# A change to a kernel

A Trainium2 kernel in raw Bass. Each change is traced through the code before it is run; then its result is given, and at the end why.

## The inputs

From the reference program:

~~~python
D_MODEL = 1024
BATCH = 1
SEQ = 512
DEPTH = 1
CHUNK = 64
SB_BLOCK = 128
SB_HEADS = 8
SB_HEAD_DIM = 64
SB_WIDTH = SB_HEADS * SB_HEAD_DIM
RET_HEADS = 8
RET_QK_DIM = 64
RET_V_DIM = 128
RET_QK_WIDTH = RET_HEADS * RET_QK_DIM
RET_V_WIDTH = RET_HEADS * RET_V_DIM
IN_COLS = 3 * SB_WIDTH + 2 * RET_QK_WIDTH + 2 * RET_V_WIDTH
N_BRANCHES = 2
ROPE_BASE = 10000.0
N_GROUPS = 4
EXPERTS_PER_GROUP = 4
N_EXPERTS = N_GROUPS * EXPERTS_PER_GROUP
TOP_K_IN_GROUP = 2
D_FF_EXPERT = 512
EPS = 1e-6
HEAD_DIM = 64
MIX_WIDTH = D_MODEL
N_HEADS_A = (MIX_WIDTH // 2) // HEAD_DIM
N_HEADS_B = (MIX_WIDTH // 2) // HEAD_DIM
D_NOPE = HEAD_DIM
D_ROPE = HEAD_DIM // 2
KV_RANK = 2 * HEAD_DIM
V_DIM = HEAD_DIM
IDX_HEADS = 8
IDX_DIM = HEAD_DIM
TOPK_MAX = 256
Q_BLOCK = 128
DILATED_PATTERNS = ((128, 1), (512, 4), (2048, 16))
CROSS_HEADS = 4
CROSS_HEAD_DIM = D_MODEL // CROSS_HEADS
MEM_TOKENS = 256
D_FF = 4 * D_MODEL
ROPE_THETA = 10000.0
NORM_EPS = 1e-6
_drawn_inputs = setup_inputs
def setup_inputs(seed=0):
    out = dict(first_inputs(seed))
    for name, value in second_inputs(seed + 1).items():
        if name != "x":
            out[name + "_2"] = value
    return out
def setup_inputs(seed=0):
    import zlib
    import numpy as np
    out = dict(_drawn_inputs(seed))
    spreads = {}
    factors = {'b_gate': 3.686,
     'ret_norm_g': 3.066,
     'b_group_router': 3.861,
     'b_expert_router': 4.508,
     'norm_mix_g_2': 3.004,
     'kv_norm_g_2': 8.0,
     'norm_cross_g_2': 8.0,
     'norm_mem_g_2': 8.0,
     'norm_mlp_g_2': 9.664,
     'norm_final_g_2': 7.425}
    for name, (base, spread) in spreads.items():
        noise = np.random.default_rng([zlib.crc32(name.encode()), seed]).standard_normal(out[name].shape)
        drawn = base * np.exp(spread * noise) if base else spread * noise
        out[name] = __import__('jax').numpy.asarray(drawn.astype(out[name].dtype))
    for name, factor in factors.items():
        out[name] = (out[name] * factor).astype(out[name].dtype)
    return out
~~~

## The kernel

This version passes the check below. Parts that the changes do not touch are left out, as marked.

~~~python
import numpy as np
import concourse.bass as bass
from concourse import mybir
F32 = mybir.dt.float32
FR = mybir.dt.float32r
I32 = mybir.dt.int32
U32 = mybir.dt.uint32
ACT = mybir.ActivationFunctionType
ALU = mybir.AluOpType
AX = mybir.AxisListType
P = 128
D = 1024
S = 512
KT = D // P
TB = S // P
HEADS = 8
HD = 64
RV = 128
NG, NE = 4, 16
# ... lines 20 to 33 left out
SEG = {512: 0, 384: 512, 128: 896, 256: 1024}
# ... lines 35 to 59 left out
def build(nc, d, stop=None):
    BASE = 16512
    def at(name, kb, shape, dt=F32):
        return nc.alloc_sbuf_tensor_at(name, shape, dt, offset=BASE + int(kb * 1024))
# ... lines 64 to 79 left out
    before = at("before", 130, [P, P])
# ... lines 81 to 87 left out
    psum = nc.alloc_psum_tensor("psum", [P, 8, 512], F32)
    flat = psum[:, :, :].rearrange("p b n -> p (b n)")
    raw_landed = [sem(f"raw_landed{b}") for b in range(RING)]
    hi_ready = sem("hi_ready")
    lo_ready = sem("lo_ready")
    tile_done = sem("tile_done")
    bank_free = sem("bank_free")
    consts_landed = sem("consts_landed")
    def load_chunk(sp, c, i=0):
# ... lines 97 to 101 left out
    def split_hi(act, c, tiles_before, i=0, ti=0):
# ... lines 103 to 107 left out
        act.activation(w_hi[c % RING][:, :], raw[c % RING][:, :], ACT.Copy).then_inc(hi_ready, 1)
# ... lines 109 to 125 left out
    def dense_sync(sp, name, after=None):
        n, k = turns(name)
        c0 = FIRST_CHUNK[name]
        def body(i):
            for b in range(k):
                load_chunk(sp, c0 + 4 + b, i)
                if after:
                    after(b)
        loop(sp, n, body)
    def dense_pool(pool, name, after=None, between=None):
        n, k = turns(name)
        c0 = FIRST_CHUNK[name]
        def body(i):
            for b in range(k):
                if after:
                    after(pool, i, b)
                split_lo(pool, c0 + 2 + b, i)
        if between:
            body(0)
            between()
            body(1)
        else:
            loop(pool, n, body)
    def dense_act(act, name, evac=None, between=None):
        n, k = turns(name)
        c0, t0, per = FIRST_CHUNK[name], FIRST_TILE[name], per_chunk(name)
        if evac and t0:
            act.wait_ge(bank_free, t0 + 4)
        def body(i):
            for b in range(k):
                for m in range(per if evac else 0):
                    j = per * b + m
                    act.wait_ge(tile_done, t0 + 1 + j + k * per * i)
                    act.wait_ge(consts_landed, N_CONSTS)
                    evac(act, i, j, (t0 + j) % 4)
                split_hi(act, c0 + 2 + b, t0 + per * (b + 1), i, k * per * i)
        if between:
            body(0)
            between()
            body(1)
        else:
            loop(act, n, body)
# ... lines 168 to 180 left out
    def dense_pe(pe, name, ah, al, n_tok=S, kts=KT, token_major=False, between=None,
# ... lines 182 to 184 left out
        def body(i):
            for b in range(k):
# ... lines 187 to 190 left out
                for m in range(per):
                    j = per * b + m
                    bank = (t0 + j) % 4
# ... lines 194 to 212 left out
    n_squared, n_added, n_summed, n_rooted, n_inverted, n_scaled, n_high, n_low = (
        sem("norm_" + x) for x in ("squared", "added", "summed", "rooted", "inverted", "scaled", "high", "low"))
    norms = {"sums": 0, "all": 0, "split": 0}
    class Norm:
# ... lines 217 to 256 left out
        def square(self, act, kt):
            if kt >= 2:
                act.wait_ge(n_added, (KT - 1) * self.u + kt - 1)
            act.activation(self.sq[kt % 2][:, :], self.x[:, kt, :], ACT.Square).then_inc(n_squared, 1)
# ... lines 261 to 264 left out
        def act_split(self, act):
            if self.hi is not None:
                for kt in range(KT):
                    act.wait_ge(n_scaled, KT * self.a + kt + 1)
                    act.activation(self.hi[:, kt, :], self.y[kt % 3][:, :], ACT.Copy).then_inc(n_high, 1)
# ... lines 270 to 283 left out
        def vector_invert(self, dve):
            dve.wait_ge(n_rooted, self.u + 1)
            dve.reciprocal(self.rstd[:, :], self.rms[:, :]).then_inc(n_inverted, 1)
# ... lines 287 to 311 left out
    def link(dve, ins):
        steps["dve"] += 1
        ins.then_inc(dve_step, 1)
# ... lines 315 to 344 left out
    fills = sem("fills")
    with nc.Block() as block:
# ... lines 347 to 360 left out
        def _(pool):
            pool.memset(ones[:, :], 1.0).then_inc(fills, 1)
            pool.memset(neg_ones[:, :], -1.0).then_inc(fills, 1)
# ... lines 364 to 372 left out
        def _(act):
# ... lines 374 to 378 left out
            dense_act(act, "sb_q", lambda e, i, j, bank: e.activation(
                sb_q[:, j, :], psum[:, bank, :], ACT.Copy, scale=HD ** -0.5).then_inc(bank_free, 1))
            dense_act(act, "sb_k", lambda e, i, j, bank: e.activation(
                sb_k[:, j, :], psum[:, bank, :], ACT.Copy).then_inc(bank_free, 1))
            dense_act(act, "sb_v", lambda e, i, j, bank: e.activation(
                sb_v[:, j % 4, 256 * (j // 4):256 * (j // 4) + 256], psum[:, bank, 0:256], ACT.Copy)
                .then_inc(bank_free, 1))
        @block.tensor
        def _(pe):
            pe.wait_ge(fills, 2)
# ... lines 389 to 394 left out
    Z = [flat[:, 1536 * b:1536 * b + SPAN] for b in range(2)]
# ... lines 396 to 401 left out
    with nc.Block() as block:
        @block.tensor
        def _(pe):
            pe.wait_ge(bank_free, FIRST_TILE["gate_sb"] + 4)
            def scores(h):
                r = HD * (h % 2)
                if h >= 2:
                    pe.wait_ge(w_done, h - 1)
                for j in range(TB):
                    o, n = span(j)
                    mm = pe.matmul(Z[h % 2][:, o:o + n], sb_k[r:r + HD, h // 2, j * P:(j + 1) * P],
                                   sb_q[r:r + HD, h // 2, j * P:S], start=(j != 3), stop=True, skip_group_check=True)
                mm.then_inc(z_done, 1)
            def logs(h):
                pe.wait_ge(lm_done, h + 1)
                for j in range(TB):
                    o, n = span(j)
                    mm = pe.matmul(Z[h % 2][:, o:o + n], neg_tri[:, :], za[h % 2][:, o:o + n],
                                   start=False, stop=True, skip_group_check=True)
                    for j2 in range(j + 1, TB):
                        o2, n2 = span(j2)
                        mm = pe.matmul(Z[h % 2][:, o + n - n2:o + n], neg_ones[:, :], za[h % 2][:, o2:o2 + n2],
                                       start=False, stop=True, skip_group_check=True)
                mm.then_inc(c_done, 1)
            def values(h):
                r = HD * (h % 2)
# ... lines 428 to 430 left out
                for j in range(TB):
                    o, n = span(j)
                    mm = pe.matmul(psum[r:r + HD, 6 + h // 2 % 2, S - n:S], sb_v[:, j, h * HD:(h + 1) * HD],
                                   zw[h % 2][:, o:o + n], start=(j == 0), stop=(j == TB - 1), skip_group_check=True)
# ... lines 435 to 459 left out
        def _(act):
# ... lines 461 to 474 left out
            def high(p):
                act.wait_ge(y_done, 2 * p + 2)
                act.activation(y_hi[:, p, :], psum[:, 6 + p % 2, :], ACT.Copy).then_inc(y_high, 1)
# ... lines 478 to 487 left out
        def _(pool):
            def mask(buf, done):
                for j in range(TB):
                    o, _ = span(j)
                    ins = pool.affine_select(out=buf[:, o:o + P], in_=buf[:, o:o + P], compare_op=ALU.is_gt, fill=0.0,
                                             base=0, pattern=[[1, P]], channel_multiplier=-1)
                ins.then_inc(done, 1)
# ... lines 495 to 503 left out
    ret_q = at("ret_q", 144, [P, 4, S])
    ret_k = at("ret_k", 152, [P, 4, S])
    ret_v = at("ret_v", 160, [P, TB, D])
    rotated, moved = sem("rotated"), [sem(f"rotated_moved{b}") for b in range(2)]
    rot_counts = {"rotated": 0, "moved": [0, 0]}
    class Rotary:
# ... lines 510 to 523 stand in the diff
                eng.wait_ge(*self.free[v])
        def vector(self, dve, name, pairs, narrow=False):
            dve.wait_ge(bank_free, FIRST_TILE[name] + 4)
            for q in range(pairs):
                u = self.first[name] + q
# ... lines 529 to 532 left out
                if u >= 2:
                    dve.wait_ge(*self.free[u - 2])
                if narrow:
                    dve.tensor_tensor(t[0][:, :], a, cos32[:, :], ALU.mult).then_inc(bank_free, 1)
                    dve.tensor_tensor(t[1][:, :], b, sin32[:, :], ALU.mult).then_inc(bank_free, 1)
                else:
                    dve.tensor_tensor(t[0][:, :], a, cos64[:, :], ALU.mult)
# ... lines 540 to 553 stand in the diff
            for h in range(heads):
                for half in range(2):
# ... lines 556 to 562 stand in the diff
            to = {"ret_q": ret_q, "ret_k": ret_k}.get(name)
            dense_sync(sp, name, after=to and (lambda b: rot1.move(sp, name, to, b)))
    def gate_gpsimd(pool):
        for name in names3:
            dense_pool(pool, name, after=(lambda e, i, b: rot1.pool(e, name, b)) if name in rot1.first else None)
    def gate_scalar(act):
        dense_act(act, "gate_sb", lambda e, i, j, bank: e.activation(
            gate[:, bass.ds(4 * i + j, 1), :], psum[:, bank:bank + 1, :], ACT.Sigmoid,
            bias=cols[:, bass.ds(4 * i + j + COLS["bgate"], 1)]).then_inc(bank_free, 1))
        for name in ("sb_out", "ret_q", "ret_k"):
            dense_act(act, name)
        dense_act(act, "ret_v", lambda e, i, j, bank: e.activation(
            ret_v[:, j % 4, bass.ds(512 * i + 256 * (j // 4), 256)], psum[:, bank, 0:256], ACT.Copy)
            .then_inc(bank_free, 1))
    def gate_vector(dve):
        def gated(e, i, j, bank):
            e.wait_ge(tile_done, FIRST_TILE["sb_out"] + j + 1)
            e.tensor_tensor(mix[:, j, :], psum[:, bank, :], gate[:, j, :], ALU.mult).then_inc(bank_free, 1)
        dve.wait_ge(bank_free, FIRST_TILE["sb_out"] + 4)
        dense_vector(dve, "sb_out", gated)
        rot1.vector(dve, "ret_q", 2)
        rot1.vector(dve, "ret_k", 2)
    def gate_tensor(pe):
        dense_pe(pe, "gate_sb", x_hi, x_lo)
        dense_pe(pe, "sb_out", y_hi, y_lo, kts=4)
        dense_pe(pe, "ret_q", x_hi, x_lo)
        dense_pe(pe, "ret_k", x_hi, x_lo)
# ... lines 590 to 593 left out
    rq = [[at(f"ret_{n}{b}", 96 + 2 * k + 8 * b, [P, S]) for b in range(2)] for k, n in enumerate(("sq", "rms", "rstd"))]
# ... lines 595 to 605 left out
    def retention_tensor(pe):
        rot1.wait(pe, "ret_k", 1)
        pe.wait_ge(bank_free, FIRST_TILE["ret_g"] + 4)
        def scores(h):
            r = HD * (h % 2)
            if h >= 2:
                pe.wait_ge(rp_done, h - 1)
            for j in range(TB):
                o, n = span(j)
                mm = pe.matmul(Z[h % 2][:, o:o + n], ret_k[r:r + HD, h // 2, j * P:(j + 1) * P],
                               ret_q[r:r + HD, h // 2, j * P:S], start=(j != 3), stop=True, skip_group_check=True)
            mm.then_inc(rs_done, 1)
        def values(h):
# ... lines 619 to 621 left out
            for j in range(TB):
                o, n = span(j)
                mm = pe.matmul(psum[:, 6 + h % 2, S - n:S], ret_v[:, j, h * RV:(h + 1) * RV],
                               prod[h % 2][:, o:o + n], start=(j == 0), stop=(j == TB - 1), skip_group_check=True)
# ... lines 626 to 638 left out
    def retention_vector(dve):
        def decayed(h):
# ... lines 641 to 644 left out
            for j in range(TB):
                o, n = span(j)
                ins = dve.tensor_tensor(prod[h % 2][:, o:o + n], Z[h % 2][:, o:o + n], dec[h % 2][:, 0:n], ALU.mult)
            ins.then_inc(rp_done, 1)
# ... lines 649 to 660 left out
    def retention_scalar(act):
        for h in range(HEADS + 1):
            if h < HEADS:
                act.wait_ge(rv_done, h + 1)
                act.activation(ret_y[:, h, :], psum[:, 6 + h % 2, :], ACT.Copy).then_inc(rc_done, 1)
# ... lines 666 to 684 left out
    norm_mem = Norm("norm_mem", mem, "mem", 184, n_tok=MEM, hi=m_high, lo=m_low, bank=7, rstd_kb=140, y_kb=141)
# ... lines 686 to 689 left out
    def mix_sync(sp):
        sp.wait_ge(rv_done, HEADS)
        sp.dma_start(mem[:, :, :], d["mem"]).then_inc(mem_landed, 16)
        for name in names5:
            dense_sync(sp, name)
    def mix_gpsimd(pool):
        for name in names5:
            dense_pool(pool, name)
    def mix_scalar(act):
        t0, c0 = FIRST_TILE["ret_g"], FIRST_CHUNK["ret_g"]
        norm_mem.act_sum(act, lambda e, kt: e.wait_ge(mem_landed, 16), root=False)
        def high(t):
            act.wait_ge(g_mul, t + 1)
            act.activation(y_hi[:, t, :], g_tmp[t % 4][:, :], ACT.Copy).then_inc(g_hi, 1)
# ... lines 704 to 719 left out
        for t in range(KT):
            act.wait_ge(m_add, t + 1)
            act.activation(x_hi[:, t, :], mix[:, t, :], ACT.Copy).then_inc(m_hi, 1)
# ... lines 723 to 822 left out
    both = small("both", [P, TB, NE])
# ... lines 824 to 854 left out
    with nc.Block() as block:
        @block.sync
        def _(sp):
            for t, n in ((w_router, "w_router"), (b_router, "b_router"), (ranks, "ranks"), (dest, "dest"), (empty, "empty")):
                sp.dma_start(t[tuple([slice(None)] * len(t.shape))], d[n]).then_inc(r_in, 16)
# ... lines 860 to 872 left out
        def _(pe):
# ... lines 874 to 881 left out
            def rows(q):
# ... lines 883 to 906 left out
        def _(act):
            def rows(q):
# ... lines 909 to 919 left out
            dense_act(act, "k_mem", lambda e, i, j, bank: e.activation(
                kc_out[:, 4 * i + j, :], psum[:, bank, 0:MEM], ACT.Copy).then_inc(bank_free, 1), between=lambda: [rows(1), rows(2)])
# ... lines 922 to 931 left out
        def _(dve):
# ... lines 933 to 951 left out
            for q in range(TB):
                ins = dve.tensor_tensor(ml4[:, q], ml4[:, q], wide(gpen[:, q, :], [P, NG, 4], 2), ALU.add)
# ... lines 954 to 960 left out
            for k in range(2):
                ins = dve.tensor_tensor(pick[:, k], eoh[:, k], wide(ranks[:, NG + NE:NG + 2 * NE], [P, TB, NE], 1), ALU.mult)
            link(dve, ins)
            for k in range(2):
                ins = dve.tensor_reduce(eid[:, k, :], pick[:, k], AX.X, ALU.add)
            link(dve, ins)
            dve.wait_ge(rank_done, 1)
            for k in range(2):
                ins = dve.tensor_tensor(pick[:, k], psum[:, 6, 0:TB * NE].rearrange("p (q e) -> p q e", e=NE),
                                        eoh[:, k], ALU.mult)
            link(dve, ins)
            for k in range(2):
                ins = dve.tensor_reduce(rank[:, k, :], pick[:, k], AX.X, ALU.add)
# ... lines 974 to 1040 left out
    with nc.Block() as block:
# ... lines 1042 to 1147 left out
        def _(act):
            def rows_t(n, b):
                act.wait_ge(tr[0], 2 * n + b + 1)
                act.activation(xt[b][:, 0:4, :].rearrange("p k n -> p (k n)"), psum[:, 6, :], ACT.Copy)\
                   .then_inc(tr_ev[0], 1)
            def body(n, i, r):
# ... lines 1154 to 1156 left out
                for b in range(2):
                    for half in range(2):
# ... lines 1159 to 1165 left out
                        act.activation(yo[b][:, half * 512:half * 512 + 512], psum[:, 4 + half, :], ACT.Copy)\
# ... lines 1167 to 1189 left out
    ys1, ys2, yt_done, yt_added = (sem("moe_sum_" + n) for n in ("first", "both", "transposed", "added"))
    hg = [at(f"h_gained{b}", 192 + 4 * b, [P, KT, P]) for b in range(2)]
    esq = [at(f"end_sq{b}", 48 + 4 * b, [P, KT, P]) for b in range(2)]
    r2, erms, esum = (at(f"end_{n}", 56 + 2 * i, [P, S]) for i, n in enumerate(("rstd2", "rms", "mean")))
# ... lines 1194 to 1199 left out
    norm3.rstd = r12
    with nc.Block() as block:
# ... lines 1202 to 1265 left out
        def _(pe):
            def sums(q):
                for m in range(2):
                    pe.wait_ge(esq_done, 2 * q + m + 1)
                    for kt in range(KT):
                        mm = pe.matmul(psum[:, 5 + m, q * P:(q + 1) * P], ones[:, :], esq[m][:, kt, :],
                                       start=(kt == 0 and q == 0), stop=(kt == KT - 1), skip_group_check=True)
# ... lines 1273 to 1279 left out
                    mm = pe.transpose(psum[:, 1 + n % 4, k * P:(k + 1) * P],
                                      ysum[:, q, (4 * half + k) * P:(4 * half + k + 1) * P], ident[:, :])
                mm.then_inc(yt_done, 1)
                if half and q >= 1:
                    sums(q - 1)
# ... lines 1285 to 1296 stand in the diff
    v_b = at("v_b", 199, [P, TB, S])
    w_eff = at("w_eff", 207, [P, TB, HEADS])
# ... lines 1299 to 1309 stand in the diff
            "latents_t_read", "q_lat", "q_lat_read", "index", "index_relu", "index_added", "index_masked", "residual"))
    INDEX = [(qt, h, SEG[P * (qt + 1)], P * (qt + 1)) for qt in range(1, TB) for h in range(HEADS)]
    names = ("q_idx", "k_idx", "ckv_wi", "q_nope", "q_rope", "k_rope", "q_b", "k_b", "v_b")
    def project_sync(sp):
        sp.dma_start(w_uk[:, :, :], d["w_uk"]).then_inc(proj_in, 16)
        o = SEG[P]
# ... lines 1316 to 1322 stand in the diff
        dense_pool(pool, "ckv_wi")
        for qt in range(1, TB):
            o = SEG[P * (qt + 1)] + P * qt
            pool.wait_ge(li_added, HEADS * qt)
# ... lines 1327 to 1334 stand in the diff
    def project_scalar(act):
        norm3.act_split(act)
        dense_act(act, "q_idx")
        dense_act(act, "k_idx")
        t0 = FIRST_TILE["ckv_wi"]
        act.wait_ge(tile_done, t0 + 1)
        act.activation(c_kv[:, :], psum[:, t0 % 4, :], ACT.Copy)
        act.activation(kv_sq[:, :], psum[:, t0 % 4, :], ACT.Square).then_inc(bank_free, 1)
        act.wait_ge(tile_done, t0 + 2)
        act.activation(w_eff[:, :, :].rearrange("p q h -> p (q h)"), psum[:, (t0 + 1) % 4, 0:TB * HEADS], ACT.Copy,
                       scale=HEADS ** -0.5 * HD ** -0.5).then_inc(bank_free, 1)
        split_hi(act, FIRST_CHUNK["ckv_wi"] + 2, t0 + 2)
        act.wait_ge(kv_summed, 1)
        act.activation(kv_rms[:, :], psum[:, 4, :], ACT.Sqrt, scale=1.0 / P, bias=col("eps")).then_inc(kv_rooted, 1)
        for u in range(len(INDEX)):
            n = INDEX[u][3]
            act.wait_ge(li_done, u + 1)
# ... lines 1352 to 1371 stand in the diff
        rot2.vector(dve, "k_idx", 1)
        dve.wait_ge(kv_rooted, 1)
        dve.reciprocal(kv_rstd[:, :], kv_rms[:, :]).then_inc(kv_inverted, 1)
        dve.wait_ge(kv_inverted, 1)
        dve.scalar_tensor_tensor(out=c_kv[:, :], in0=c_kv[:, :], scalar=col("kv"), in1=kv_rstd[:, :],
                                 op0=ALU.mult, op1=ALU.mult).then_inc(kv_normed, 1)
        dve.wait_ge(bank_free, FIRST_TILE["ckv_wi"] + 2 + 4)
        for u, (qt, h, o, n) in enumerate(INDEX):
            dve.wait_ge(li_relu, u + 1)
            if h == 0:
                dve.tensor_scalar(bias[:, o:o + n], relu[u % 2][:, 0:n], w_eff[:, qt, h:h + 1], None, ALU.mult)\
                   .then_inc(li_added, 1)
            else:
                dve.wait_ge(li_added, u)
                dve.scalar_tensor_tensor(out=bias[:, o:o + n], in0=relu[u % 2][:, 0:n],
                                         scalar=w_eff[:, qt, h:h + 1], in1=bias[:, o:o + n],
                                         op0=ALU.mult, op1=ALU.add).then_inc(li_added, 1)
        def keep_eight(qt):
            o, n = SEG[P * (qt + 1)], P * (qt + 1)
            link(dve, dve.max(top8[:, :], bias[:, o:o + n]))
            link(dve, dve.match_replace(bias[:, o:o + n], top8[:, :], bias[:, o:o + n], -3e38))
        rounds8 = [qt for qt in range(1, TB) for _ in range(TOPK // 8)]
        turns8 = [lambda: rot2.vector(dve, "q_rope", 2, True), lambda: rot2.vector(dve, "k_rope", 1, True), lambda: rot2.vector(dve, "q_b", 2),
                  lambda: rot2.vector(dve, "k_b", 2)]
        dve.wait_ge(li_masked, TB - 1)
        done = 0
        for k, turn in enumerate(turns8):
            upto = len(rounds8) * (5, 8, 10, 12)[k] // 12
            for qt in rounds8[done:upto]:
                keep_eight(qt)
            done = upto
            turn()
        for qt in rounds8[done:]:
            keep_eight(qt)
# ... lines 1406 to 1408 left out
    def project_tensor(pe):
        dense_pe(pe, "q_idx", x_hi, x_lo, norm=norm3)
        dense_pe(pe, "k_idx", x_hi, x_lo)
# ... lines 1412 to 1420 left out
        for q in range(TB):
            for kt in range(KT):
                tok = slice(q * P, (q + 1) * P)
                out = psum[:, (t0 + 1) % 4, q * HEADS:(q + 1) * HEADS]
                pe.matmul(out, x_hi[:, kt, tok], wh[:, 1, kt, 0:HEADS], start=(q == 0 and kt == 0), stop=False,
                          skip_group_check=True)
                pe.matmul(out, x_hi[:, kt, tok], wl[:, 1, kt, 0:HEADS], start=False, stop=False,
                          skip_group_check=True)
                mm = pe.matmul(out, x_lo[:, kt, tok], wh[:, 1, kt, 0:HEADS], start=False, stop=(kt == KT - 1),
                               skip_group_check=True)
        mm.then_inc(tile_done, 1)
        pe.wait_ge(bank_free, t0 + 1 + 4)
        pe.matmul(psum[:, 4, :], ones[:, :], kv_sq[:, :], start=True, stop=True).then_inc(kv_summed, 1)
        rot2.wait(pe, "k_idx", 0)
        pe.wait_ge(kv_rooted, 1)
        pe.wait_ge(x1_done, KT)
        for u, (qt, h, o, n) in enumerate(INDEX):
            r = HD * (h % 2)
            if u >= 4:
                pe.wait_ge(li_relu, u - 3)
            mm = pe.matmul(psum[:, 4 + u % 4, 0:n], q_i[r:r + HD, h // 2, qt * P:(qt + 1) * P],
                           k_i[r:r + HD, 0, 0:n], start=True, stop=True)
            mm.then_inc(li_done, 1)
        dense_pe(pe, "q_nope", x_hi, x_lo)
        pe.wait_ge(li_relu, len(INDEX))
        pe.wait_ge(kv_normed, 1)
        for q in range(TB):
            mm = pe.transpose(psum[:, 7, q * P:(q + 1) * P], c_kv[:, q * P:(q + 1) * P], ident[:, :])
        mm.then_inc(ct_done, 1)
        pe.wait_ge(proj_in, 32)
        pe.wait_ge(bank_free, FIRST_TILE["q_nope"] + 4 + 4)
        for h in range(HEADS):
            r = HD * (h % 2)
            if h == 3:
# ... lines 1455 to 1461 stand in the diff
        dense_pe(pe, "v_b", x_hi, x_lo, token_major=True)
    A_HEADS = 2 * HEADS
    score = [at(f"score{b}", 48 + 5 * b, [P, SPAN]) for b in range(2)]
    prob_t = [at(f"prob_t{b}", 58 + 5 * b, [P, SPAN]) for b in range(2)]
    dil_bias = at("dil_bias", 68, [P, SPAN])
# ... lines 1467 to 1473 stand in the diff
                                  "latents_read", "values", "values_high", "values_low"))
    def attend_sync(sp):
        sp.wait_ge(tile_done, FIRST_TILE["out2"])
        sp.dma_start(w_uv[:, :, :], d["w_uv"]).then_inc(a_in, 16)
        sp.dma_start(dil_bias[:, :], d["dil_bias"]).then_inc(a_in, 16)
    def attend_tensor(pe):
        def scores(h):
            if h >= 2:
                pe.wait_ge(t_read, h - 1)
            for qt in reversed(range(TB)):
                n = P * (qt + 1)
# ... lines 1485 to 1497 stand in the diff
                pe.wait_ge(ready, h + 1)
            for j in range(TB):
                o, n = span(j)
                for qt in range(j, TB):
                    src = SEG[P * (qt + 1)] + P * j
                    dst = o + P * (qt - j)
                    mm = pe.transpose(Z[h % 2][:, dst:dst + P], score[h % 2][:, src:src + P], ident[:, :])
            mm.then_inc(t_done, 1)
        def values(h):
            r = HD * (h % 2)
# ... lines 1508 to 1512 left out
            else:
                out = psum[r:r + HD, 7, :]
                if h % 2 == 0:
                    pe.wait_ge(av_low, h // 2)
            for j in range(TB):
                o, n = span(j)
                lhs = c_tok[:, j, :] if h < HEADS else v_b[:, j, (h % HEADS) * HD:(h % HEADS + 1) * HD]
                mm = pe.matmul(out[:, S - n:S], lhs, prob_t[h % 2][:, o:o + n], start=(j == 0), stop=(j == TB - 1),
                               skip_group_check=True)
            mm.then_inc(ol_done if h < HEADS else av_done, 1)
        def from_latents(h):
            r = HD * (h % 2)
            pe.wait_ge(ol_read, h + 1)
            if h == 0:
                pe.wait_ge(a_in, 32)
            if h % 2 == 0 and h >= 2:
                pe.wait_ge(av_low, h // 2)
# ... lines 1530 to 1536 stand in the diff
            if h + 1 < A_HEADS:
                scores(h + 1)
            if h < A_HEADS:
                transposes(h)
            if 2 <= h <= HEADS + 1:
# ... lines 1542 to 1544 left out
    def attend_vector(dve):
# ... lines 1546 to 1549 left out
        def softmax(h):
            b = h % 2
            scale = (HD + 32) ** -0.5 if h < HEADS else HD ** -0.5
# ... lines 1553 to 1559 left out
            for lo, hi, blocks in ((0, S, (3,)), (S, SPAN, (0, 1, 2))):
                link(dve, dve.tensor_tensor(score[b][:, lo:hi], Z[b][:, lo:hi], (bias if h < HEADS else dil_bias)[:, lo:hi],
                                            ALU.add))
                for qt in blocks:
                    n = P * (qt + 1)
                    ins = dve.tensor_reduce(smax[b][:, qt:qt + 1], score[b][:, SEG[n]:SEG[n] + n], AX.X, ALU.max)
                link(dve, ins)
                dve.tensor_scalar(snmax[b][:, blocks[0]:blocks[-1] + 1], smax[b][:, blocks[0]:blocks[-1] + 1], -scale, None,
                                  ALU.mult).then_inc(s_read, 1)
        def normalise(h):
# ... lines 1570 to 1573 left out
            for qt in range(2):
                n = P * (qt + 1)
                ins = dve.tensor_scalar(score[b][:, SEG[n]:SEG[n] + n], score[b][:, SEG[n]:SEG[n] + n],
                                        sinv[b][:, qt:qt + 1], None, ALU.mult)
            ins.then_inc(s_norm, 1)
# ... lines 1579 to 1588 left out
    def attend_scalar(act):
        def high(p):
            act.wait_ge(av_done, 2 * p + 2)
            act.activation(y_hi[:, p, :], psum[:, 7, :], ACT.Copy).then_inc(av_high, 1)
        def exp(h):
            b = h % 2
            scale = (HD + 32) ** -0.5 if h < HEADS else HD ** -0.5
            act.wait_ge(s_read, 2 * h + 1)
            for qt in reversed(range(TB)):
                if qt == TB - 2:
                    act.wait_ge(s_read, 2 * h + 2)
                n = P * (qt + 1)
                ins = act.activation(score[b][:, SEG[n]:SEG[n] + n], score[b][:, SEG[n]:SEG[n] + n], ACT.Exp,
                                     bias=snmax[b][:, qt:qt + 1], scale=scale, accum_out=ssum[b][:, qt:qt + 1])
            ins.then_inc(s_exp, 1)
        def normalise(h):
            b, n, o = h % 2, S, SEG[S]
            act.wait_ge(s_inv, h + 1)
            act.activation(score[b][:, o:o + n], score[b][:, o:o + n], ACT.Copy, scale=sinv[b][:, 3:4])\
               .then_inc(s_norm_act, 1)
        def copy_t(h):
# ... lines 1610 to 1614 left out
            act.activation(prob_t[h % 2][:, :], Z[h % 2], ACT.Copy).then_inc(t_read, 1)
        def copy_latents(h):
# ... lines 1617 to 1619 left out
            act.activation(o_lat[h % 2][:, :], psum[:, 6, :], ACT.Copy).then_inc(ol_read, 1)
# ... lines 1621 to 1662 left out
    norm_cross = Norm("norm_cross", res, "cross", 160, hi=x_hi, lo=x_lo, bank=4)
    norm_mlp = Norm("norm_mlp", res, "mlp", 160, hi=x_hi, lo=x_lo, bank=4)
# ... lines 1665 to 1669 left out
    cmx, cnm, csm, cin = ([at(f"{n}{b}", 192 + (4 * i + b) / 32, [P, TB]) for b in range(2)]
                          for i, n in enumerate(("cmax", "cnmax", "csum", "cinv")))
# ... lines 1672 to 1674 left out
    with nc.Block() as block:
# ... lines 1676 to 1687 left out
        def _(act):
            residual_act(act, "out2", norm_cross)
            norm_cross.act_split(act)
            dense_act(act, "q_cross", lambda e, i, j, bank: e.activation(
                qc[:, bass.ds(4 * i + j, 1), :], psum[:, bank:bank + 1, :], ACT.Copy).then_inc(bank_free, 1))
            def exp(h):
                act.wait_ge(cs_max, h + 1)
                for q in range(TB):
                    ins = act.activation(cs[h % 2][:, q, :], flat[:, 1024 * (h % 2) + 256 * q:1024 * (h % 2) + 256 * (q + 1)],
                                         ACT.Exp, bias=cnm[h % 2][:, q:q + 1], scale=CH_DIM ** -0.5,
                                         accum_out=csm[h % 2][:, q:q + 1])
                ins.then_inc(cs_exp, 1)
# ... lines 1700 to 1705 left out
            def high(t):
                act.wait_ge(cv_done, t + 1)
                act.activation(y_hi[:, t, :], psum[:, 6 + t % 2, :], ACT.Copy).then_inc(cv_high, 1)
# ... lines 1709 to 1803 left out
    with nc.Block() as block:
# ... lines 1805 to 1819 left out
        def _(act):
            norm_mlp.act_split(act)
            for name in ORDER:
# ... lines 1823 to 1834 left out
                elif name != LAST:
                    dense_act(act, name)
# ... lines 1837 to 1871 left out
def dump(nc, d, sem, what):
    s = sem("dumped")
    with nc.Block() as block:
        @block.sync
        def _(sp):
            for i, (t, o, n) in enumerate(what):
# ... lines 1878 to 1880 left out
def _chunks(w, kts=KT):
    k, n = w.shape
    per = CHUNK_COLS // (kts * P)
    w = w.reshape(kts, P, n // (per * P), per, P)
    return np.ascontiguousarray(w.transpose(2, 1, 3, 0, 4)).reshape(-1, P, CHUNK_COLS)
def _halves(width, heads, first):
    c = np.arange(width * heads).reshape(heads, 2, width // 2) + first * width
# ... lines 1888 to 1890 left out
def _cols(g):
    return np.asarray(g).reshape(-1, P).T
def _layout(v):
    a = {k: np.asarray(x) for k, x in v.items()}
    w_in, w_in2 = a["w_in"][0], a["w_in_2"][0]
    rope_half = [np.concatenate(_halves(HD, 4, 0)), np.concatenate(_halves(HD, 4, 4))]
# ... lines 1897 to 1900 left out
    r = np.arange(256).reshape(8, 32)
# ... lines 1902 to 1906 left out
    parts = {
        "sb_q": w_in[:, o[0]:o[1]], "sb_k": w_in[:, o[1]:o[2]], "sb_v": w_in[:, o[2]:o[3]],
        "gate_sb": wg[:, :D], "sb_out": a["w_sb_out"][0],
        "ret_q": w_in[:, o[3] + rh], "ret_k": w_in[:, o[4] + rh], "ret_v": w_in[:, o[5]:o[6]],
        "ret_g": w_in[:, o[6]:o[7]], "gate_ret": wg[:, D:], "ret_out": a["w_ret_out"][0], "out": a["w_out"][0],
        "q_nope": w_in2[:, o2[0]:o2[1]], "q_rope": w_in2[:, o2[1] + qr], "k_rope": w_in2[:, o2[3] + kr],
        "ckv_wi": _pad(np.concatenate([w_in2[:, o2[2]:o2[3]], w_in2[:, o2[6]:o2[7]]], axis=1), 256),
        "q_idx": w_in2[:, o2[4] + rh], "k_idx": w_in2[:, o2[5] + ki],
        "q_b": w_in2[:, o2[7] + rh], "k_b": w_in2[:, o2[8] + rh], "v_b": w_in2[:, o2[9]:o2[10]],
# ... lines 1916 to 1918 left out
    for g in range(4):
        parts[f"up{g}"] = wu[:, g * D:(g + 1) * D]
        parts[f"down{g}"] = wd[g * D:(g + 1) * D, :]
    w_dense = np.concatenate([_chunks(parts[n], 4 if n == "sb_out" else KT) for n, _ in LAYERS])
    assert w_dense.shape[0] == N_CHUNKS
    def expert(w, k, n):
        return w[0].reshape(NE, 2, k // 256, P, n).transpose(0, 1, 3, 2, 4).reshape(NE, 2, P, CHUNK_COLS)
    ge, ue = expert(a["w_exp_gate"], D, FF), expert(a["w_exp_up"], D, FF)
    de = expert(a["w_exp_down"], FF, D)
    gu = np.concatenate([ge, ue], axis=1).reshape(PAIRS, 8, P, CHUNK_COLS)
    w_moe = np.concatenate([gu, de.reshape(PAIRS, 4, P, CHUNK_COLS)], axis=1)
# ... lines 1930 to 1944 left out
    seen = cc[None, :] // 64 >= i[:, None] // 64
    decay = np.exp(log_gamma[:, None, None] * dist) * seen * HD ** -0.5
    rel = (np.arange(S)[:, None] - np.arange(S)[None, :])
    count = ((rel >= 0) & (rel <= 128)).astype(float) + ((rel >= 0) & (rel % 4 == 0)) + ((rel >= 0) & (rel % 16 == 0))
    dil = np.where(count > 0, np.log(np.maximum(count, 1)) * HD ** 0.5, -BIG)
# ... lines 1950 to 1955 left out
    wuk, wuv = a["w_uk_2"][0], a["w_uv_2"][0]
    small = np.concatenate([a["w_group_router"][0], a["w_expert_router"][0]], axis=1)
    return {
        "x": np.ascontiguousarray(a["x"][0].T.reshape(KT, P, S).transpose(1, 0, 2)),
        "mem": np.ascontiguousarray(a["mem_2"][0].T.reshape(KT, P, MEM).transpose(1, 0, 2)),
        "w_dense": w_dense, "w_moe": np.ascontiguousarray(w_moe[:, MOE_AHEAD:]),
        "w_moe_ahead": np.roll(w_moe[:, :MOE_AHEAD], -1, axis=0), "cols": np.ascontiguousarray(params),
# ... lines 1963 to 1969 stand in the diff
        "cos64": np.cos(angle(FREQ)).astype(f32), "sin64": np.sin(angle(FREQ)).astype(f32),
        "cos32": np.cos(angle(FREQ_R)).astype(f32), "sin32": (sign * np.sin(angle(FREQ_R))).astype(f32),
        "decay": decay.astype(f32), "dil_bias": dil_bias.astype(f32), "causal": causal.astype(f32),
        "ranks": np.broadcast_to(np.concatenate([4.0 - np.arange(4), 16.0 - np.arange(16), np.arange(16)]),
                                 (P, 36)).astype(f32),
# ... lines 1975 to 1977 left out
def kernel(_stop=None, **inputs):
# ... lines 1979 to 1989 left out
    return got.transpose(1, 0, 2).reshape(D, S).T[None]
~~~

## The check

Each version is built for the chip and then run in the instruction-level simulator with its race detector on. The run must end, and the outputs must be finite and agree with the reference within bounds. A version can fail by a data race, a semaphore race, a deadlock, NaN or inf, wrong values, a read of memory that it has not written, or a refusal by the build. The simulator fills memory that was never written with NaN and refuses most reads of bytes that still belong to an earlier tile.

## Change 1, to the kernel above

~~~diff
--- before.py
+++ after.py
@@ -510,14 +510,14 @@
         def __init__(self, tag, temps_kb, layers):
             self.t = [[at(f"{tag}_t{b}{n}", temps_kb[b] + 2 * n, [P, S]) for n in range(4)] for b in range(2)]
             self.first, self.added, self.free, n = {}, [], [], rot_counts
-            for name, pairs, heads in layers:
+            for name, pairs, moves in layers:
                 self.first[name] = len(self.added)
                 for _ in range(pairs):
                     b = len(self.added) % 2
                     n["rotated"] += 2
                     self.added.append(n["rotated"])
-                    n["moved"][b] += 16 * 2 * heads
-                    self.free.append((moved[b], n["moved"][b]) if heads else (rotated, self.added[-1]))
+                    n["moved"][b] += 16 * moves
+                    self.free.append((moved[b], n["moved"][b]) if moves else (rotated, self.added[-1]))
         def wait(self, eng, name, q):
             u = self.first[name] + q
             for v in (u - 1, u):
@@ -540,14 +540,22 @@
                     dve.tensor_tensor(t[3][:, :], a, sin64[:, :], ALU.mult).then_inc(bank_free, 1)
                     dve.tensor_tensor(t[1][:, :], b, sin64[:, :], ALU.mult)
                     dve.tensor_tensor(t[2][:, :], b, cos64[:, :], ALU.mult).then_inc(bank_free, 1)
-        def pool(self, pool, name, q, narrow_out=None):
+        def pool(self, pool, name, q, narrow=False, narrow_out=None):
             t = self.t[(self.first[name] + q) % 2]
             pool.wait_ge(bank_free, FIRST_TILE[name] + 2 * q + 2 + 4)
-            if narrow_out is not None:
+            if narrow:
+                narrow_out = t[0][:, :] if narrow_out is None else narrow_out
                 pool.tensor_tensor(narrow_out, t[0][:, :], t[1][:, :], ALU.add).then_inc(rotated, 2)
             else:
                 pool.tensor_tensor(t[0][:, :], t[0][:, :], t[1][:, :], ALU.subtract).then_inc(rotated, 1)
                 pool.tensor_tensor(t[2][:, :], t[2][:, :], t[3][:, :], ALU.add).then_inc(rotated, 1)
+        def move_narrow(self, sp, name, out, q):
+            u = self.first[name] + q
+            sp.wait_ge(rotated, self.added[u])
+            for h in range(4):
+                r = HD * (1 - h % 2)
+                sp.dma_start(out[r:r + 32, 4 * q + h, :], self.t[u % 2][0][32 * h:32 * h + 32, :])\
+                  .then_inc(moved[u % 2], 16)
         def move(self, sp, name, out, q, heads=4):
             u = self.first[name] + q
             sp.wait_ge(rotated, self.added[u])
@@ -556,7 +564,7 @@
                     r = HD * (h % 2) + 32 * half
                     sp.dma_start(out[r:r + 32, 2 * q + h // 2, :], self.t[u % 2][2 * half][32 * h:32 * h + 32, :])\
                       .then_inc(moved[u % 2], 16)
-    rot1 = Rotary("rot1", (88, 104), [("ret_q", 2, 4), ("ret_k", 2, 4)])
+    rot1 = Rotary("rot1", (88, 104), [("ret_q", 2, 8), ("ret_k", 2, 8)])
     names3 = ("gate_sb", "sb_out", "ret_q", "ret_k", "ret_v")
     def gate_sync(sp):
         for name in names3:
@@ -1285,12 +1293,11 @@
             sums(TB - 1)
     if stop == "mid":
         return dump(nc, d, sem, [(res, 0, 8)])
-    qn = at("q_nope", 144, [P, 4, S])
-    q_lat = at("q_lat", 152, [P, HEADS, S])
-    q_r = at("q_rope", 168, [P, 2, S])
-    k_r = at("k_rope", 172, [P, S])
-    c_kv = at("c_kv", 174, [P, S])
-    c_tok = at("c_tok", 176, [P, TB, P])
+    q_a = at("q_sparse", 144, [P, HEADS, S])
+    k_a = at("k_sparse", 160, [P, HEADS, S])
+    k_r = at("k_rope", 176, [P, S])
+    c_kv = at("c_kv", 90, [P, S])
+    c_tok = at("c_tok", 94, [P, TB, P])
     bias = at("kept_bias", 178, [P, SPAN])
     q_b = at("q_b", 183, [P, 4, S])
     k_b = at("k_b", 191, [P, 4, S])
@@ -1299,11 +1306,11 @@
     top8 = at("top8", 207.25, [P, 8])
     q_i = at("q_idx", 80, [P, 4, S])
     k_i = at("k_idx", 88, [P, 1, S])
-    w_uk = at("w_uk", 92, [P, 4, P])
+    w_uk = at("w_uk", 92, [P, HEADS, HD])
     relu = [at(f"relu{b}", 140 + 2 * b, [P, S]) for b in range(2)]
-    kv_sq, kv_rms, kv_rstd = (at(f"kv_{n}", 152 + 2 * i, [P, S]) for i, n in enumerate(("sq", "rms", "rstd")))
-    rot2 = Rotary("rot2", (96, 104), [("q_idx", 2, 4), ("k_idx", 1, 2), ("q_rope", 2, 0), ("k_rope", 1, 0), ("q_b", 2, 4),
-                                      ("k_b", 2, 4)])
+    kv_sq, kv_rms, kv_rstd = (at(f"kv_{n}", 183 + 2 * i, [P, S]) for i, n in enumerate(("sq", "rms", "rstd")))
+    rot2 = Rotary("rot2", (96, 104), [("q_idx", 2, 8), ("k_idx", 1, 4), ("q_rope", 2, 4), ("k_rope", 1, 0), ("q_b", 2, 8),
+                                      ("k_b", 2, 8)])
     proj_in, kv_squared, kv_summed, kv_rooted, kv_inverted, kv_normed, ct_done, ct_read, ql_done, \
         ql_read, li_done, li_relu, li_added, li_masked, x1_done = (sem("proj_" + n) for n in (
             "in", "kv_squared", "kv_summed", "kv_rooted", "kv_inverted", "kv_normed", "latents_t",
@@ -1316,7 +1323,10 @@
         sp.dma_start(bias[:, o:o + P], d["causal"][:, o:o + P]).then_inc(proj_in, 16)
         for name in names:
             to = {"q_idx": q_i, "k_idx": k_i, "q_b": q_b, "k_b": k_b}.get(name)
-            dense_sync(sp, name, after=to and (lambda b: rot2.move(sp, name, to, b, heads=2 if name == "k_idx" else 4)))
+            if name == "q_rope":
+                dense_sync(sp, name, after=lambda b: rot2.move_narrow(sp, name, q_a, b))
+            else:
+                dense_sync(sp, name, after=to and (lambda b: rot2.move(sp, name, to, b, heads=2 if name == "k_idx" else 4)))
     def project_gpsimd(pool):
         dense_pool(pool, "q_idx", after=lambda e, i, b: rot2.pool(e, "q_idx", b))
         dense_pool(pool, "k_idx", after=lambda e, i, b: rot2.pool(e, "k_idx", b))
@@ -1327,8 +1337,8 @@
             pool.affine_select(out=bias[:, o:o + P], in_=bias[:, o:o + P], compare_op=ALU.is_ge, fill=-BIG,
                                base=0, pattern=[[-1, P]], channel_multiplier=1).then_inc(li_masked, 1)
         dense_pool(pool, "q_nope")
-        dense_pool(pool, "q_rope", after=lambda e, i, b: rot2.pool(e, "q_rope", b, narrow_out=q_r[:, b, :]))
-        dense_pool(pool, "k_rope", after=lambda e, i, b: rot2.pool(e, "k_rope", b, narrow_out=k_r[:, :]))
+        dense_pool(pool, "q_rope", after=lambda e, i, b: rot2.pool(e, "q_rope", b, narrow=True))
+        dense_pool(pool, "k_rope", after=lambda e, i, b: rot2.pool(e, "k_rope", b, narrow=True, narrow_out=k_r[:, :]))
         dense_pool(pool, "q_b", after=lambda e, i, b: rot2.pool(e, "q_b", b))
         dense_pool(pool, "k_b", after=lambda e, i, b: rot2.pool(e, "k_b", b))
         dense_pool(pool, "v_b")
@@ -1352,20 +1362,34 @@
             if u >= 2:
                 act.wait_ge(li_added, u - 1)
             act.activation(relu[u % 2][:, 0:n], psum[:, 4 + u % 4, 0:n], ACT.Relu).then_inc(li_relu, 1)
-        dense_act(act, "q_nope", lambda e, i, j, bank: e.activation(
-            qn[:, j, :], psum[:, bank, :], ACT.Copy).then_inc(bank_free, 1))
+        def q_nope(e, i, j, bank):
+            e.activation(q_a[0:HD, 2 * j, :], psum[0:HD, bank, :], ACT.Copy)
+            e.activation(q_a[HD:P, 2 * j + 1, :], psum[HD:P, bank, :], ACT.Copy).then_inc(bank_free, 1)
+        dense_act(act, "q_nope", q_nope)
         act.wait_ge(ct_done, 1)
         act.activation(c_tok[:, :, :].rearrange("p q c -> p (q c)"), psum[:, 7, :], ACT.Copy).then_inc(ct_read, 1)
         for h in range(HEADS):
+            r = HD * (h % 2)
             act.wait_ge(ql_done, h + 1)
-            act.activation(q_lat[:, h, :], psum[:, 4 + h % 4, :], ACT.Copy).then_inc(ql_read, 1)
+            act.activation(k_a[r:r + HD, h, :], psum[r:r + HD, 4 + h % 4, :], ACT.Copy).then_inc(ql_read, 1)
         for name in ("q_rope", "k_rope", "q_b", "k_b"):
             dense_act(act, name)
+            if name == "q_b":
+                rot2.wait(act, "k_rope", 0)
+                for r, odd in ((HD, 0), (0, 1)):
+                    for h in range(odd, HEADS, 2):
+                        ins = act.activation(k_a[r:r + 32, h, :], k_r[r:r + 32, :], ACT.Copy)
+                ins.then_inc(ql_read, 1)
         dense_act(act, "v_b", lambda e, i, j, bank: e.activation(
             v_b[:, j % 4, 256 * (j // 4):256 * (j // 4) + 256], psum[:, bank, 0:256], ACT.Copy).then_inc(bank_free, 1))
     def project_vector(dve):
         norm3.vector_split(dve, ready=lambda: None)
         rot2.vector(dve, "q_idx", 2)
+        for t in (q_a, k_a):
+            for rows, odd in ((slice(96, 128), 0), (slice(32, 64), 1)):
+                for h in range(odd, HEADS, 2):
+                    ins = dve.memset(t[rows, h, :], 0.0)
+        ins.then_inc(fills, 1)
         for kt in range(KT):
             dve.scalar_tensor_tensor(out=res[:, kt, :], in0=res[:, kt, :], scalar=col("end1", kt), in1=r1[:, :],
                                      op0=ALU.mult, op1=ALU.mult).then_inc(x1_done, 1)
@@ -1455,7 +1479,7 @@
                 pe.wait_ge(ct_read, 1)
             if h >= 4:
                 pe.wait_ge(ql_read, h - 3)
-            pe.matmul(psum[:, 4 + h % 4, :], w_uk[r:r + HD, h // 2, :], qn[r:r + HD, h // 2, :], start=True, stop=True)\
+            pe.matmul(psum[r:r + HD, 4 + h % 4, :], w_uk[:, h, :], c_kv[:, :], start=True, stop=True)\
               .then_inc(ql_done, 1)
         for name in ("q_rope", "k_rope", "q_b", "k_b"):
             dense_pe(pe, name, x_hi, x_lo)
@@ -1467,7 +1491,7 @@
     o_lat = [at(f"o_lat{b}", 73 + 2 * b, [P, S]) for b in range(2)]
     smax, snmax, ssum, sinv = ([at(f"{n}{b}", 77 + (4 * i + b) / 32, [P, TB]) for b in range(2)]
                                for i, n in enumerate(("smax", "snmax", "ssum", "sinv")))
-    w_uv = at("w_uv", 144, [P, HEADS, HD])
+    w_uv = at("w_uv", 92, [P, HEADS, HD])
     a_in, s_done, s_read, s_exp, s_inv, s_norm, s_norm_act, s_norm_pool, t_done, t_read, ol_done, ol_read, av_done, av_high, av_low = (
         sem("att_" + n) for n in ("in", "scores", "scores_read", "exp", "inverted", "normed", "normed_act",
                                   "normed_pool", "probs_t", "probs_t_read", "latents",
@@ -1485,13 +1509,11 @@
                 o = SEG[n]
                 out, q = Z[h % 2][:, o:o + n], slice(qt * P, (qt + 1) * P)
                 if h < HEADS:
-                    r = 32 * (h % 4)
-                    parts = [(q_lat[:, h, q], c_kv[:, 0:n]), (q_r[r:r + 32, h // 4, q], k_r[r:r + 32, 0:n])]
+                    lhs, rhs = q_a[:, h, q], k_a[:, h, 0:n]
                 else:
                     r, g = HD * (h % 2), h % HEADS // 2
-                    parts = [(q_b[r:r + HD, g, q], k_b[r:r + HD, g, 0:n])]
-                for k, (lhs, rhs) in enumerate(parts):
-                    mm = pe.matmul(out, lhs, rhs, start=(k == 0 and qt != 0), stop=(k == len(parts) - 1), skip_group_check=True)
+                    lhs, rhs = q_b[r:r + HD, g, q], k_b[r:r + HD, g, 0:n]
+                mm = pe.matmul(out, lhs, rhs, start=(qt != 0), stop=True, skip_group_check=True)
             mm.then_inc(s_done, 1)
         def transposes(h):
             for ready in (s_norm, s_norm_act, s_norm_pool):
@@ -1530,7 +1552,8 @@
             pe.matmul(psum[r:r + HD, 7, :], w_uv[:, h, :], o_lat[h % 2][:, :], start=True, stop=True)\
               .then_inc(av_done, 1)
         pe.wait_ge(bank_free, FIRST_TILE["out2"] + 4)
-        pe.wait_ge(ql_read, HEADS)
+        pe.wait_ge(ql_read, HEADS + 1)
+        pe.wait_ge(fills, 3)
         rot2.wait(pe, "k_b", 1)
         scores(0)
         for h in range(A_HEADS + 1):
@@ -1963,7 +1986,7 @@
         "w_router": np.ascontiguousarray(small.reshape(KT, P, NR).transpose(1, 0, 2)),
         "b_router": np.ascontiguousarray(np.broadcast_to(
             np.concatenate([a["b_group_router"][0], a["b_expert_router"][0]])[None, :], (P, NR))),
-        "w_uk": np.ascontiguousarray(wuk.reshape(4, P, P).transpose(1, 0, 2)),
+        "w_uk": np.ascontiguousarray(wuk.transpose(2, 0, 1)),
         "w_uv": np.ascontiguousarray(wuv.transpose(1, 0, 2)),
         "ident": np.eye(P, dtype=f32), "neg_tri": -(i[:, None] >= i[None, :]).astype(f32),
         "before": (i[:, None] < i[None, :]).astype(f32),
~~~

### Trace

1. The hunks in order.
 - `Rotary.__init__`: the third layer field becomes a count of moves; `moved` totals are now `16 * moves`.
 - `Rotary.pool`: gains `narrow`, with `narrow_out` defaulting to `t[0]`. `move_narrow` is new: four DMAs per pair into `out`.
 - `rot1` field 4 becomes 8.
 - Buffers: `q_a` 144-160, `k_a` 160-176, `k_r` 176-178, `c_kv` 90-92, `c_tok` 94-96, `w_uk` [128, 8, 64] at 92-94, `kv_*` at 183-189. `rot2` counts change.
 - `project_sync`: `q_rope` now calls `move_narrow`.
 - `project_gpsimd`: narrow arguments.
 - `project_scalar`: two half copies per `q_nope` tile, half-bank copies into `k_a`, rope copies from `k_r` with a ninth `ql_read`.
 - `project_vector`: sixteen memsets, then one `fills` increment.
 - `project_tensor`: a new `w_uk` matmul.
 - `w_uv` moves to 92. `scores` becomes one matmul. New waits on `ql_read` 9 and `fills` 3. The host layout of `w_uk` changes.

2. Rotary counts. `rot1` has four units with 8 moves each: `rotated` 8, `moved[0]` and `moved[1]` 256 each, the same as 2*4 moves before. In `rot2` the units are q_idx 0,1, k_idx 2, q_rope 3,4, k_rope 5, q_b 6,7, k_b 8,9. `added` runs 10, 12, 14, 16, 18, 20, 22 and on to 28. `moved[0]`: u0 384, u2 448, u4 512, u6 640, u8 768. `moved[1]`: u1 384, u3 448, u5 none, u7 576, u9 704. `move` with `heads=2` issues 4 DMAs, so 64, matching k_idx; `move_narrow` issues 4, so 64, matching q_rope. The totals agree with the issued DMAs.

3. Reuse of the temporaries. Does unit 5 overwrite `t[0]` of set 1 while unit 3's DMAs still read it? `if u >= 2: dve.wait_ge(*self.free[u - 2])` gives `moved[1] >= 448`, the full sum through unit 3. Unit 6 waits `moved[0] >= 512`; unit 7 waits `rotated >= 20`, after Pool has read set 1. The Trainium skill warns that an intermediate DMA count proves nothing; all of these are full sums. The next user of each semaphore starts only after the preceding full sum, so later increments cannot stand in for earlier ones.

4. Pool narrow add: for `q_rope`, `pool.tensor_tensor(narrow_out, t[0], t[1], ALU.add)` runs in place over identical positions, after `pool.wait_ge(bank_free, ...)`, which covers both DVE multiplies. `move_narrow` waits `rotated` 16 for unit 3 and 18 for unit 4. For q=0, h=0: rows 0-31 go to `q_a[64:96, 0]`; h=1: rows 32-63 go to `q_a[0:32, 1]`; q=1, h=3: rows 96-127 go to `q_a[0:32, 7]`. The old read `q_r[32*(h%4), h//4]` names the same heads.

5. Coverage of `q_a`. For tile j, rows 0-63 go to head 2j and rows 64-127 to head 2j+1; j=3 ends with heads 6 and 7. Even heads: nope 0-63, rope 64-95, memset 96-127. Odd heads: rope 0-31, memset 32-63, nope 64-127. No row is unwritten and none is written twice, so DMA, ACT and DVE do not race here.

6. Coverage of `k_a`. The matmul writes `psum[r:r + HD, 4 + h % 4, :]` and ACT reads the same rows into `k_a[r:r+HD, h]`. Rope copies: r=64 for even heads, r=0 for odd. Memset rows match those of `q_a`. `k_r` already served rows 0, 32, 64 and 96 as replicas in the old score operand, so rows 64 and 0 both hold the key rope. All 128 rows are finite. Starts are 0, 32, 64 and 96, with lengths that stay within the partitions.

7. New matmul: `w_uk[:, h, :]` is [128, 64], `c_kv` is [128, 512], output 64 rows of one bank. The host array [8, 64, 128] transposed by (2, 0, 1) gives [128, 8, 64], filling the tile. The product is the key for head h; its dot product with q_nope is the old latent score reassociated. The read of `c_kv` follows `pe.wait_ge(kv_normed, 1)`, and `proj_in` 32 covers the weight. Head 3 waits `ct_read` for bank 7; heads 4-7 wait `ql_read` 1-4. `start=True` clears the written quadrants of a bank whose reader has finished.

8. Does the ACT wait inside the q_b turn deadlock? `rot2.wait(act, "k_rope", 0)` waits on units 4 and 5: `moved[0] >= 512` and `rotated >= 20`. It comes after every split of `dense_act(act, "q_b")`. Pool's k_rope add stands before its k_rope split, and DVE's k_rope turn needs only q_rope's moves and k_rope's tiles. SP's unit-3 move needs chunk c0, its unit-4 move chunk c0+1; chunks are loaded four ahead (`load_chunk(sp, c0 + 4 + b, i)`), so both are already in. Pool's second q_rope add follows the split of c0+2, also loaded and split by ACT before its new wait. Nothing awaited lies behind that wait, so no cycle is found.

9. Count of `ql_read`: eight head copies plus one on the last rope copy, 9, equal to `HEADS + 1`. All come from ACT, whose queue the Trainium skill states is strict FIFO, so the ninth covers the `q_nope` copies as well. The DMA part of `q_a` is covered by `rot2.wait(pe, "k_b", 1)`: `moved[0] >= 768` and `moved[1] >= 704` include units 3 and 4.

10. `fills`: two Pool increments are printed and `pe.wait_ge(fills, 2)` matches them; the DVE increment is the third, much later. `pe.wait_ge(fills, 3)` needs all three. Lines 364 to 372 are left out; nothing printed adds another. DVE is FIFO, so the increment on the last memset follows the other fifteen.

11. Space and overlap. 144+16, 160+16, 176+2 and 178+5 adjoin without overlap; `k_i` ends at 90, `c_kv` 92, `w_uk` 94, `c_tok` 96, where the rotary temps begin. The top end is unchanged. `kv_*` at 183-189 share bytes with `q_b`. Its first DMA waits on unit 6's rotation, downstream of DVE work after `kv_normed`; PE's `kv_sq` read precedes `kv_summed`, then `kv_rooted`. That is ordered.

12. `w_uv` over `w_uk`: SP waits `tile_done >= FIRST_TILE["out2"]`. The `w_uk` matmuls precede the q_rope tiles on PE, and matmuls complete in program order per the Trainium skill. So the overwrite is ordered. The printed attention buffers lie below 80, so none covers the now longer-lived 144-178.

13. Could the early memsets destroy a live buffer? They follow `rot2.vector(dve, "q_idx", 2)`, whose tiles consumed all of `x_hi` and `x_lo`, so norm3's scratch is spent. `r1` is read right after; its allocation is left out. If it lay in 144-176 its rows would be zeroed, but no printed line puts it there. The same reservation covers the early ACT writes at 90 and 183.

14. Scores: `start=(qt != 0)` runs qt 3, 2, 1, 0. The segment at 896 falls in the bank that qt=2 cleared with its columns untouched, so qt=0 overwrites. The single K=128 product replaces the two-part sum exactly.

15. Weighing: the riskiest new access is the score read of all 128 rows of `q_a` and `k_a`. It is closed by `ql_read` 9, `fills` 3 and the `k_b` wait together. No fault was found in printed lines; the remaining doubt is the unprinted placement of `r1`. The forecast is a pass.

Verdict before the run: it passes the check (chance of passing: 82 in 100).

### Result

The version passed the check.

## Why change 1 passed

A near version failed with a data race:

~~~text
RaceCondition: Serialization hazard (Pool instruction with Q7 core 6 writing SBUF partitions 96-111 then Pool instruction with Q7 core 0 writing SBUF partitions 96-111): the earlier instruction is Pool instruction #216 and engine Pool is only synchronized with Pool instructions through #212 when the current instruction issues; two Q7 cores both reading, or both writing, the same 16 SBUF partitions at the same time can corrupt data and hang the Pool engine (seen on trn2 hardware). Make the Pool engine wait for the earlier instruction's completion before it issues the current one.
Earlier instruction:
[cut]
~~~

From that version to this one:

~~~diff
--- before.py
+++ after.py
@@ -1332,9 +1332,4 @@
         dense_pool(pool, "k_idx", after=lambda e, i, b: rot2.pool(e, "k_idx", b))
         dense_pool(pool, "ckv_wi")
-        for t in (q_a, k_a):
-            for rows, odd in ((slice(96, 128), 0), (slice(32, 64), 1)):
-                for h in range(odd, HEADS, 2):
-                    ins = pool.memset(t[rows, h, :], 0.0)
-        ins.then_inc(fills, 1)
         for qt in range(1, TB):
             o = SEG[P * (qt + 1)] + P * qt
@@ -1391,4 +1386,9 @@
         norm3.vector_split(dve, ready=lambda: None)
         rot2.vector(dve, "q_idx", 2)
+        for t in (q_a, k_a):
+            for rows, odd in ((slice(96, 128), 0), (slice(32, 64), 1)):
+                for h in range(odd, HEADS, 2):
+                    ins = dve.memset(t[rows, h, :], 0.0)
+        ins.then_inc(fills, 1)
         for kt in range(KT):
             dve.scalar_tensor_tensor(out=res[:, kt, :], in0=res[:, kt, :], scalar=col("end1", kt), in1=r1[:, :],
~~~

The riskiest new access is the score matmul reading all 128 rows of `q_a` and `k_a`. Even heads have rows 0-63, 64-95 and 96-127 filled by nope, rope and memset; odd heads have the two halves exchanged, with rope in rows 0-31, memset in 32-63 and nope in 64-127. `pe.wait_ge(ql_read, HEADS + 1)`, `pe.wait_ge(fills, 3)` and `rot2.wait(pe, "k_b", 1)` cover ACT, DVE and the DMAs.

The zero rows are where the near version broke. There the memsets stood on Pool, directly after `dense_pool(pool, "ckv_wi")`. Counted from the operand's start, a memset on `slice(96, 128)` gives partitions 96-111 to core 0, while a full-width instruction gives them to core 6. The message names exactly those two cores. The earlier instruction, #216, is likely the last `split_lo` of "ckv_wi", whose body is left out; Pool was synchronised only through #212.

The deciding rule comes from the message: two Q7 cores may not both write the same 16 partitions unless Pool waits. The GPSIMD page agrees that consecutive Pool instructions are no barrier between cores.

`dve.memset(t[rows, h, :], 0.0)` has no Q7 cores. The Pool compute instructions still printed start at partition 0, so their core maps agree.

On a chip. No chip run of this version is shown, and a pass in the simulator leaves that open.

The trace in hindsight. The forecast was right. Steps 5, 6, 9 and 10 carried it: row coverage and the waits before the scores. No step asked whether the engine chosen for the sixteen partial-partition memsets mattered; that near fault went unseen.

Step 12 is false in "The printed attention buffers lie below 80": `w_uv` is printed at 92, ending at 94. Its conclusion about 144-178 still holds, since 92-94 lies outside. Step 14's "exactly" holds in exact arithmetic only: as step 7 says, the score is reassociated, so the roundings differ.

Recounted and correct: `added` 10 to 28, `moved` 768 and 704, nine `ql_read`, three `fills`.

Step 13 rested on the left-out allocation of `r1`; the pass settles, for the check, that the memsets harm no needed data. Step 8 leaned partly on chunk loading whose body is left out; no deadlock occurred.

To carry over. When a change fills or writes part of the partitions, check which engine does it: on Pool, count the Q7 cores from the operand's start partition and compare with every other Pool instruction, adjacent or not, where Pool is not synchronised with the earlier of the two when the later one issues.
